# A change to a kernel

A Trainium2 kernel in raw Bass. Each change is traced through the code before it is run; then its result is given, and at the end why.

## The inputs

From the reference program:

~~~python
D_MODEL = 1024
BATCH = 1
SEQ = 512
DEPTH = 1
GRID_W = 64
D_CONV = 512
CONV_K = 31
NA_HEADS = 8
NA_HEAD_DIM = 64
D_NA = NA_HEADS * NA_HEAD_DIM
D_IN = 2 * D_CONV + 3 * D_NA
D_MIX = D_CONV + D_NA
WIN_H = 8
WIN_W = 16
QB = WIN_W
KBW = 2 * WIN_W
N_COL_BLOCKS = GRID_W // QB
N_EXPERTS = 32
TOP_K = 4
D_FF = D_MODEL
SWIGLU_LIMIT = 7.0
SWIGLU_ALPHA = 1.702
MOE_BLOCK = 128
EPS = 1e-5
kernel_name = "hybrid_conformer_conv_natten2d_moe_encoder"
_drawn_inputs = setup_inputs
def setup_inputs(seed: int = 0) -> dict:
    key = jax.random.key(seed)
    ks = jax.random.split(key, 22)
    def nrm(k, shape, scale):
        return jax.random.normal(k, shape, jnp.float32) * scale
    return {
        "x": nrm(ks[0], (BATCH, SEQ, D_MODEL), 1.0),
        "g_mix": 1.0 + nrm(ks[1], (DEPTH, D_MODEL), 0.02),
        "w_in": nrm(ks[2], (DEPTH, D_MODEL, D_IN), D_MODEL ** -0.5),
        "b_in": nrm(ks[3], (DEPTH, D_IN), 0.01),
        "conv_w": nrm(ks[4], (DEPTH, CONV_K, D_CONV), CONV_K ** -0.5),
        "conv_b": nrm(ks[5], (DEPTH, D_CONV), 0.01),
        "ln_g": 1.0 + nrm(ks[6], (DEPTH, D_CONV), 0.02),
        "ln_b": nrm(ks[7], (DEPTH, D_CONV), 0.01),
        "rpb": nrm(ks[8], (DEPTH, NA_HEADS, 2 * WIN_H - 1, 2 * WIN_W - 1), 0.02),
        "w_out": nrm(ks[9], (DEPTH, D_MIX, D_MODEL), D_MIX ** -0.5),
        "b_out": nrm(ks[10], (DEPTH, D_MODEL), 0.01),
        "g_ffn": 1.0 + nrm(ks[11], (DEPTH, D_MODEL), 0.02),
        "w_router": nrm(ks[12], (DEPTH, D_MODEL, N_EXPERTS), D_MODEL ** -0.5),
        "b_router": nrm(ks[13], (DEPTH, N_EXPERTS), 0.01),
        "w_gate": nrm(ks[14], (DEPTH, N_EXPERTS, D_MODEL, D_FF), D_MODEL ** -0.5),
        "b_gate": nrm(ks[15], (DEPTH, N_EXPERTS, D_FF), 0.01),
        "w_up": nrm(ks[16], (DEPTH, N_EXPERTS, D_MODEL, D_FF), D_MODEL ** -0.5),
        "b_up": nrm(ks[17], (DEPTH, N_EXPERTS, D_FF), 0.01),
        "w_down": nrm(ks[18], (DEPTH, N_EXPERTS, D_FF, D_MODEL), D_FF ** -0.5),
        "b_down": nrm(ks[19], (DEPTH, N_EXPERTS, D_MODEL), 0.01),
        "g_final": 1.0 + nrm(ks[20], (D_MODEL,), 0.02),
    }
def setup_inputs(seed=0):
    import zlib
    import numpy as np
    out = dict(_drawn_inputs(seed))
    spreads = {}
    factors = {'ln_b': 4.794,
     'rpb': 4.608,
     'b_gate': 8.0,
     'b_up': 8.0,
     'b_down': 8.0,
     'g_final': 8.702,
     'b_in': 2.667}
    for name, (base, spread) in spreads.items():
        noise = np.random.default_rng([zlib.crc32(name.encode()), seed]).standard_normal(out[name].shape)
        drawn = base * np.exp(spread * noise) if base else spread * noise
        out[name] = __import__('jax').numpy.asarray(drawn.astype(out[name].dtype))
    for name, factor in factors.items():
        out[name] = (out[name] * factor).astype(out[name].dtype)
    return out
~~~

## The kernel

This version passes the check below. Parts that the changes do not touch are left out, as marked.

~~~python
import numpy as np
import concourse.bass as bass
from concourse import mybir
from contextlib import ExitStack
F32 = mybir.dt.float32
F32R = mybir.dt.float32r
BF16 = mybir.dt.bfloat16
I32 = mybir.dt.int32
U32 = mybir.dt.uint32
ALU = mybir.AluOpType
ACT = mybir.ActivationFunctionType
AX = mybir.AxisListType
P = 128
SEQ, D_MODEL = 512, 1024
# ... lines 15 to 21 left out
N_EXPERTS, TOP_K, D_FF = 32, 4, 1024
# ... lines 23 to 25 left out
KD = D_MODEL // P
# ... lines 27 to 32 left out
SMALL = CAP // 2
# ... lines 34 to 38 left out
NJ = NQ * TOP_K
UNITS = 7
PIECES, PIECE = 12, 2048
KPP = PIECE // D_MODEL
# ... lines 43 to 48 stand in the diff
def encoder_kernel(nc, x, g_mix, w_in, b_in, conv_w, conv_b, ln_g, ln_b, rpb, w_out, b_out,
                   g_ffn, w_router, b_router, w_gate, b_gate, w_up, b_up, w_down, b_down,
                   g_final, out):
    ctx = ExitStack()
    with ctx:
        def sem(name):
            return ctx.enter_context(nc.semaphore(name))
# ... lines 56 to 59 left out
        def area(name, shape, dt=F32):
            at = free[0]
# ... lines 62 to 66 left out
        def over(name, at, word, shape, dt=F32R):
# ... lines 68 to 79 left out
        w_raw = [over(f"w_raw{i}", *piece_at[i], [P, PIECE], F32) for i in range(PIECES)]
        w_low = [over(f"w_low{i}", *piece_at[i], [P, PIECE]) for i in range(PIECES)]
        bias_gu = over("bias_gu", v_at, 1024, [P, D_MODEL])
        bias_d = over("bias_d", a_at, 1024, [P, D_MODEL])
        xT_high = over("xT_high", k_at, 0, [P, 2, 4 * CAP])
        xT_low = over("xT_low", k_at, 1024, [P, 2, 4 * CAP])
        x0T_high = over("x0T_high", m_at, 1024, [P, 2, 4 * CAP])
        x0T_low = over("x0T_low", m_at, 2048, [P, 2, 4 * CAP])
        hT_high = over("hT_high", m_at, 2048, [P, 2, 4 * CAP])
        hT_low = over("hT_low", m_at, 3072, [P, 2, 4 * CAP])
        xS = over("xS", k_at, 0, [P, KD, 2, SMALL])
        hS = over("hS", m_at, 2048, [P, KD, 2, SMALL])
        fold_g = over("fold_g", t_at, 0, [SMALL, D_MODEL])
        fold_u = over("fold_u", q_at, 0, [SMALL, D_MODEL])
        fold_d = over("fold_d", m_at, 1024, [SMALL, D_MODEL])
# ... lines 95 to 105 left out
        before = area_m[:, 1792:1920]
# ... lines 107 to 123 left out
        def split_parts(g):
            if g >= 16:
                ks = slice(2 * (g - 16), 2 * (g - 16) + 2)
                return unit(5)[:, ks, :], v_high[:, ks, :], win_low[4][:, ks, :]
            place, c = groups[g]
            cols = slice(c * P, (c + 1) * P)
            high = glu_high[:, g % 4] if g < 8 else q0_high[:, :, :] if g == 8 else (q_high, k_high)[place - 3][:, c]
# ... lines 131 to 188 left out
        first_slot, pos_i, slot = (over(name, t_at, 2048 + NJ * i, [P, NJ], I32)
# ... lines 190 to 193 left out
        earlier = area_t[:, 2128 + 4 * NJ:2128 + 4 * NJ + 64].rearrange("p (n a b) -> p n a b", n=NQ, a=TOP_K)
# ... lines 195 to 198 left out
        key_col, n_below, not_first, is_small, place_2, place = (area_k[:, 96 + i:97 + i] for i in range(6))
# ... lines 200 to 209 left out
        sel_gate = over("sel_gate", mean_at, 0, [P, CAP])
        sel_up = over("sel_up", v_at, 0, [P, CAP])
        half_gate = over("half_gate", v_at, 640, [P, CAP])
        half_up = over("half_up", v_at, 768, [P, CAP])
# ... lines 214 to 221 left out
        small = sb("small", [P, 24])
# ... lines 223 to 237 left out
        pair = [ctx.enter_context(nc.psum_tensor(f"pair{i}", [P, 1024], F32)) for i in range(4)]
        bank = [pair[i // 2][:, 512 * (i % 2):512 * (i % 2 + 1)] for i in range(8)]
# ... lines 240 to 242 left out
        raw_piece = [sem(f"raw_piece{i}") for i in range(PIECES)]
# ... lines 244 to 322 left out
        xg_transposed = sem("xg_transposed")
        high_ready = sem("high_ready")
        low_ready = sem("low_ready")
        piece_used = sem("piece_used")
        sel_in_ready = sem("sel_in_ready")
        gate_rows_ready = sem("gate_rows_ready")
        gate_rows_turned = sem("gate_rows_turned")
        gate_cols_ready = sem("gate_cols_ready")
        late_gates_ready = sem("late_gates_ready")
        late_rows_known = sem("late_rows_known")
# ... lines 333 to 346 left out
        xT_high_ready = sem("xT_high_ready")
        xT_low_ready = sem("xT_low_ready")
        silu_done = sem("silu_done")
        u_limited = sem("u_limited")
# ... lines 351 to 353 left out
        hT_low_ready = sem("hT_low_ready")
        y_ready = sem("y_ready")
        y_stored = sem("y_stored")
# ... lines 357 to 373 left out
        def piece_src(i, e):
            return w_rows[i // 4][e, :, (i % 4) * PIECE:(i % 4 + 1) * PIECE]
# ... lines 376 to 382 left out
        OUT_BANKS = ((0, 1), (2, 3), (4, 6), (5, 7))
# ... lines 384 to 387 left out
        MEAN_AT, CENTRE_AT, SQUARE_AT, BOUT_AT, TURN_AT = 16, 19, 20, 23, 23
# ... lines 389 to 392 left out
        def turned_at(i, behind):
            at = [10, TURN_AT, 26, 34]
# ... lines 395 to 397 left out
        def _(sp):
            for n in range(NQ):
                sp.dma_start(h[:, n, :], x_blocks[n]).then_inc(x_loaded[n], 16)
            sp.dma_start(stage[0:20, 0, :], b_in[0].rearrange("(c p) -> c p", p=P)).then_inc(stage_loaded, 16)
            sp.dma_start(stage[0:CONV_K * CC, 1, :],
                         conv_w[0].rearrange("k (c p) -> (k c) p", p=P)).then_inc(stage_loaded, 16)
            for n in range(NQ):
                sp.wait_ge(x_loaded[n], 16)
            for i, col in enumerate((1, 0, 2, 3, 4)):
                sp.dma_start(unit(1 + i), win_v[:, :, col * HALF:(col + 1) * HALF]).then_inc(win_loaded[i], 16)
            spare = y_rows[LATE * CAP:, :].rearrange("(p i) (j f) -> p (i j) f", p=CAP, f=HALF)
            sp.wait_ge(zeros_ready, 1)
            sp.dma_start(spare, zeros[0:CAP].unsqueeze(1).to_broadcast([CAP, spare.shape[1], spare.shape[2]])).then_inc(y_stored, 16)
            sp.wait_ge(rpb_tile_loaded, 16)
            for c in range(QB):
                sp.dma_start(rpb_pad[c], rpb_tile[:, :]).then_inc(rpb_stored, 16)
            sp.wait_ge(rpb_stored, 16 * QB)
            copy_size = (HEADS * RPB_H + 1) * RPB_PITCH
            for pair in range(HEADS // 2):
                if pair:
                    sp.wait_ge(tables_ready, 8 * pair)
                for r in range(N_ROWS):
# ... lines 420 to 422 left out
                    sp.dma_start(raw_bias[r::N_ROWS, :, :], src).then_inc(raw_loaded, 16)
                if pair == 0:
                    halves = y_rows[0:LATE * CAP, :].rearrange("(m s i) (j f) -> (i j) m s f", s=4, i=SMALL, f=HALF)[:, :, 2, :]
                    sp.dma_start(halves, zeros.unsqueeze(1).to_broadcast([P, LATE // 2, HALF])).then_inc(halves_zeroed, 16)
            def load(i, e):
                sp.dma_start(w_raw[i][:, :], piece_src(i, e)).then_inc(raw_piece[i], 16)
            sp.wait_ge(proj_done, 12)
            sp.dma_start(unit(1), wout_v[:, :, HALF:]).then_inc(wout_loaded[1], 16)
            sp.wait_ge(proj_done, 20)
            sp.dma_start(unit(6), wout_v[:, :, 0:HALF]).then_inc(wout_loaded[0], 16)
            sp.dma_start(bout_raw, bass.AP(b_out.tensor, b_out.offset, [[0, 64], [1, D_MODEL]])).then_inc(bout_loaded, 16)
            for i in range(3):
                load(i, 0)
            sp.wait_ge(wout_done, 2 * NQ)
            for i in range(3, 5):
                load(i, 0)
# ... lines 439 to 445 stand in the diff
                load(i, e)
# ... lines 447 to 467 stand in the diff
            trips = sp.value_load(n_ovf[0:1, 0:1], min_val=0, max_val=MAX_OVERFLOW)
            with sp.If(trips > 0):
                sp.wait_ge(late_added, NQ)
                with sp.Fori(0, trips) as t:
                    e = sp.value_load(ovf_exp[0:1, bass.ds(t, 1)], min_val=0, max_val=N_EXPERTS - 1)
                    for i in range(PIECES):
                        reload(i, e, EXTRA_BASE - PIECES + PIECES * t + i)
            for n in range(NQ):
                sp.wait_ge(final_ready, n + 1)
                sp.dma_start(out_blocks[n], out_tile[n]).then_inc(out_stored, 16)
            sp.wait_ge(out_stored, 16 * NQ)
        @block.gpsimd
        def _(pool):
# ... lines 481 to 484 left out
            g.memset(before, 1.0).then_inc(consts_ready, 1)
# ... lines 486 to 497 left out
            g.tensor_copy(before_b[:, :], before).then_inc(consts_ready, 1)
# ... lines 499 to 535 left out
            def expert_at(b):
                return pool.value_load(order[0:1, bass.ds(b, 1)], min_val=0, max_val=N_EXPERTS - 1)
# ... lines 538 to 599 left out
        def _(act):
# ... lines 601 to 619 left out
            def win_high_part(g):
                loaded, high, _ = split_parts(g)
# ... lines 622 to 664 left out
            def wout_high_part(p):
                half, c = WOUT_PARTS[p]
                act.wait_ge(wout_loaded[half], 16)
                ks = slice(2 * c, 2 * c + 2)
# ... lines 669 to 717 left out
            def high_part(i, b, at):
                act.wait_ge(raw_piece[i], 16 * (b + 1))
                if not (isinstance(at, int) and at < HIGH_RING):
                    act.wait_ge(piece_used, at - AHEAD)
                s.copy(w_high[:, i % HIGH_RING, :], w_raw[i][:, :]).then_inc(high_ready, 1)
# ... lines 723 to 756 left out
            def high_last(c, at):
                act.wait_ge(raw_piece[UP + c], 16 * (N_EXPERTS + 1))
                act.wait_ge(piece_used, at - AHEAD)
                s.copy(w_high[:, (DOWN + c) % HIGH_RING, :], w_raw[UP + c][:, :]).then_inc(high_ready, 1)
# ... lines 761 to 775 left out
            s.copy(bias_d[:, :], bias_stage).then_inc(bias_high, 1)
            def rows_out(b, at, unstored=0):
                act.wait_ge(y_stored, 16 * (b + 1 - unstored))
                act.wait_ge(piece_used, at)
                s.copy(y_sb[0:CAP, :], pair[2][0:CAP, :]).then_inc(y_ready, 1)
                act.wait_ge(y_ready, b + 1 - unstored)
                act.dma_start(y_rows[bass.ds(b * CAP, CAP), :], y_sb[0:CAP, :]).then_inc(y_stored, 16)
            def rows_out_small(b, count):
                act.wait_ge(folded, count)
                s.copy(y_sb[SMALL:CAP, :], pair[2][SMALL:CAP, :]).then_inc(y_ready, 1)
                act.wait_ge(y_ready, b + 1)
                act.dma_start(y_rows[bass.ds(b * CAP + SMALL, SMALL), :], y_sb[SMALL:CAP, :]).then_inc(y_stored, 16)
            def fold_copy(to, of, at):
                act.wait_ge(piece_used, at)
                s.copy(to[:, :], of[0:SMALL, :]).then_inc(fold_copied, 1)
            def late_high_part(i, at, of):
                act.wait_ge(piece_used, at)
                s.activation(late_high[i][:, :], of[:, :], ACT.Identity, scale=row_gate[:, i:i + 1]).then_inc(late_high_ready, 1)
            def silu(b, at):
                act.wait_ge(piece_used, at)
                if not (isinstance(b, int) and b == 0):
                    act.wait_ge(h_tok_ready, b)
                s.activation(g_silu, pair[0][0:CAP, :], ACT.Silu, scale=SWIGLU_ALPHA).then_inc(silu_done, 1)
            def silu_small(b, count):
                act.wait_ge(folded, count)
                s.activation(g_silu[SMALL:, :], pair[0][SMALL:CAP, :], ACT.Silu, scale=SWIGLU_ALPHA).then_inc(silu_done, 1)
            def turned():
                return pair[3][:, :].rearrange("p (b t) -> p b t", b=2)[:, :, 0:4 * CAP]
            def turned_small():
                return pair[3][:, :].rearrange("p (k t) -> p k t", k=KD)[:, :, SMALL:CAP]
# ... lines 806 to 833 stand in the diff
                    if i == 2:
# ... lines 835 to 850 stand in the diff
                    if i + AHEAD < DOWN:
                        high_part(i + AHEAD, j + 1, base + i + AHEAD)
                    elif i + AHEAD < PIECES:
                        high_part(i + AHEAD, j, base + i + AHEAD)
                    else:
# ... lines 856 to 867 stand in the diff
                high_part(at % DOWN, at // DOWN, at)
                if i == UP:
                    silu(0, UP)
                    xS_part(1)
            act_even(0, 0)
            with act.Fori(0, N_EXPERTS // 2 - 2) as jj:
# ... lines 874 to 880 stand in the diff
            act.wait_ge(hT_low_ready, N_EXPERTS)
            late_high_part(1, EXTRA_BASE, pair[0])
            act.wait_ge(overflow_ready, 2)
            trips = act.value_load(n_ovf[0:1, 0:1], min_val=0, max_val=MAX_OVERFLOW)
            with act.If(trips > 0):
                act.wait_ge(late_added, NQ)
                xT_high_part(N_EXPERTS)
                with act.Fori(0, trips) as t:
                    base, b = PIECES * t + EXTRA_BASE, t + N_EXPERTS
                    for i in range(DOWN):
                        high_extra(i, t, base + i)
                    silu(b, base + UP)
                    for i in range(DOWN, PIECES):
# ... lines 894 to 904 left out
        def _(dve):
# ... lines 906 to 933 left out
            for n in range(NQ + 1):
# ... lines 935 to 940 left out
                if n:
# ... lines 942 to 945 left out
                    for half, high_done in enumerate((xnT_dve, xnT_act)):
                        dve.wait_ge(high_done, n)
                        ks = slice(4 * half, 4 * half + 4)
# ... lines 949 to 956 left out
            def win_low_part(g):
                loaded, high, low = split_parts(g)
# ... lines 959 to 1043 left out
            def wout_low_part(p):
                half, c = WOUT_PARTS[p]
                ks = slice(2 * c, 2 * c + 2)
# ... lines 1047 to 1111 left out
            def low_part(i, at):
                dve.wait_ge(high_ready, at + 1)
                v.tensor_tensor(w_low[i][:, :], w_raw[i][:, :], w_high[:, i % HIGH_RING, :].bitcast(F32),
                                ALU.subtract).then_inc(low_ready, 1)
            low_part(0, 0)
            dve.wait_ge(bias_high, 2)
            v.tensor_tensor(bias_gu[32:64, :], bias_stage[32:64, :], bias_gu[32:64, :].bitcast(F32),
                            ALU.subtract).then_inc(bias_split, 1)
            v.scalar_tensor_tensor(bias_gu[96:128, :], bias_stage[96:128, :], 1.0, bias_gu[96:128, :].bitcast(F32),
                                   ALU.add, ALU.subtract).then_inc(bias_split, 1)
# ... lines 1122 to 1144 left out
            def low_last(c, at):
                dve.wait_ge(high_ready, at + 1)
                v.tensor_tensor(w_low[UP + c][:, :], w_raw[UP + c][:, :], w_high[:, (DOWN + c) % HIGH_RING, :].bitcast(F32),
                                ALU.subtract).then_inc(low_ready, 1)
# ... lines 1149 to 1153 left out
            def wide(ap, n):
                return ap.unsqueeze(2).to_broadcast([ap.shape[0], ap.shape[1], n])
            def across(ap, n):
                return ap.unsqueeze(1).to_broadcast([ap.shape[0], n, ap.shape[1]])
# ... lines 1158 to 1165 stand in the diff
            then(v.tensor_tensor(exp_1h, across(iota_f[:, 0:N_EXPERTS], NJ), wide(place_j[:, :], N_EXPERTS), ALU.is_equal))
            with nc.allow_low_precision(reason="zeros and ones"):
                v.tensor_reduce(chosen[:, :, :], exp_1h.rearrange("p (n j) e -> p n e j", j=TOP_K), AX.X, ALU.add).then_inc(chosen_ready, 1)
            dve.wait_ge(chosen_ready, 1)
# ... lines 1170 to 1190 left out
            v.tensor_scalar(sorted_rhs[:, 2, :], iota_f[:, 0:N_EXPERTS], place, c_flt[:, 2:3], ALU.is_equal, ALU.mult).then_inc(sorted_ready, 1)
# ... lines 1192 to 1264 left out
            def split_down_bias():
                dve.wait_ge(bias_high, 3)
                v.tensor_tensor(bias_d[32:64, :], bias_stage[32:64, :], bias_d[32:64, :].bitcast(F32),
                                ALU.subtract).then_inc(bias_split, 1)
            def dense_gates():
# ... lines 1270 to 1277 left out
                v.tensor_tensor(gate_rows[:, :, 64:96], gate_row, gate_rows[:, :, 0:32].bitcast(F32),
                                ALU.subtract).then_inc(gate_rows_ready, 1)
            def hT_low_part(b, high=hT_high, low=hT_low):
                dve.wait_ge(hT_high_ready, b + 1)
                v.scalar_tensor_tensor(low[:, :, :], turned(), 1.0 / SWIGLU_ALPHA, high[:, :, :].bitcast(F32),
                                       ALU.mult, ALU.subtract).then_inc(hT_low_ready, 1)
            def limit_up(b, at):
                dve.wait_ge(piece_used, at)
                v.tensor_scalar(u_lim, pair[1][0:CAP, :], SWIGLU_LIMIT + 1.0, 1.0 - SWIGLU_LIMIT,
                                ALU.min, ALU.max).then_inc(u_limited, 1)
            def hidden(b):
                dve.wait_ge(u_limited, b + 1)
                dve.wait_ge(silu_done, b + 1)
                if not (isinstance(b, int) and b == 0):
                    dve.wait_ge(h_transposed, b)
                v.scalar_tensor_tensor(h_tok, g_silu, SILU_TOP, u_lim, ALU.min, ALU.mult).then_inc(h_tok_ready, 1)
# ... lines 1294 to 1301 stand in the diff
                                       ALU.mult, ALU.subtract).then_inc(hT_low_ready, 1)
            def limit_up_small(b, count):
                dve.wait_ge(folded, count)
                v.tensor_scalar(u_lim[SMALL:, :], pair[1][SMALL:CAP, :], SWIGLU_LIMIT + 1.0, 1.0 - SWIGLU_LIMIT,
                                ALU.min, ALU.max).then_inc(u_limited, 1)
            def hidden_small(b):
                dve.wait_ge(u_limited, b + 1)
                dve.wait_ge(silu_done, b + 1)
# ... lines 1310 to 1351 stand in the diff
                n_ranked[0] += 1
                ins.then_inc(rank_step, 1)
                dve.wait_ge(rank_step, n_ranked[0])
            def order_experts():
# ... lines 1356 to 1372 left out
            for i in range(DOWN):
                at = i + AHEAD
# ... lines 1375 to 1386 left out
                if i == 4:
                    dve.wait_ge(bias_split, 3)
                    dve.wait_ge(gate_rows_turned, 1)
                    v.tensor_copy(gate_cols[:, :, :], bank[4].rearrange("p (n t) -> p n t", n=NQ)).then_inc(gate_cols_ready, 1)
# ... lines 1391 to 1393 left out
            def know(ins):
                known[0] += 1
                ins.then_inc(late_rows_known, 1)
                dve.wait_ge(late_rows_known, known[0])
            def late_onehots():
                know(v.tensor_reduce(row_gate, bank[5][:, COLS:COLS + 4].rearrange("p (b s) -> p b s", b=2), AX.X, ALU.add))
                know(v.tensor_copy(row_tok, tok_tab[:, LATE:N_EXPERTS]))
                for n in range(NQ):
                    know(v.tensor_scalar(row_tile[:, :, n], row_tok, -float(n * P), None, ALU.add))
                dve.wait_ge(silu_done, 1)
                v.tensor_tensor(late_1h[:, :, :, :].rearrange("p b n t -> p (b n) t"), across(iota_f[:, :], 2 * NQ),
                                wide(row_tile.rearrange("p b n -> p (b n)"), P), ALU.is_equal).then_inc(late_1h_ready, 1)
            def add_row(k):
                r, n = row_order[k]
                i = n * TOP_K + r
                dve.wait_ge(rows_back[k % ROW_SEMS], 16 * (k // ROW_SEMS + 1))
                if k:
                    dve.wait_ge(combined, k)
# ... lines 1412 to 1423 stand in the diff
                v.scalar_tensor_tensor(late_low[i][:, :], of[:, :], row_gate[:, i:i + 1], late_high[i][:, :].bitcast(F32),
                                       ALU.mult, ALU.subtract).then_inc(late_low_ready, 1)
            late_low_part(0, pair[2])
            for k in range(5, 9):
                add_row(k)
            late_low_part(1, pair[0])
# ... lines 1430 to 1432 left out
            late_sum = [pair[1], pair[2], pair[3], pair[0]]
# ... lines 1434 to 1465 left out
        def _(pe):
# ... lines 1467 to 1490 left out
            for g in range(16):
# ... lines 1492 to 1498 left out
                _, high, low = split_parts(g)
# ... lines 1500 to 1548 left out
            def project_attn(n):
# ... lines 1550 to 1553 left out
                for half in range(2):
                    to = bank[OUT_BANKS[n][half]][:, :]
# ... lines 1556 to 1560 left out
            def project_conv(n):
# ... lines 1562 to 1564 left out
                for half in range(2):
                    to = bank[OUT_BANKS[n][half]][:, :]
# ... lines 1567 to 1660 left out
            def transpose_x(b):
                pe.wait_ge(xg_loaded, 16 * (b + 1))
                for k in range(KD):
                    last = t.transpose(bank[6 + k // 4][:, (k % 4) * CAP:(k % 4 + 1) * CAP], xg[0:CAP, k::KD],
                                       ident[0:CAP, 0:CAP])
                last.then_inc(xg_transposed, 1)
            def transpose_h(b):
                pe.wait_ge(h_tok_ready, b + 1)
                for k in range(KD):
# ... lines 1670 to 1679 stand in the diff
                        hi, lo = w_high[:, i % HIGH_RING, cols], w_low[i][:, cols]
                        t.matmul(to[half], tok_high, hi, start=(opens and kk == 0), stop=False)
# ... lines 1682 to 1691 stand in the diff
                        t.matmul(to[half], rows, w_high[:, i % HIGH_RING, cols], start=(opens and kk == 0), stop=False)
                        last = t.matmul(to[half], rows, w_low[i][:, cols], start=False, stop=(k == KD - 1))
                last.then_inc(piece_used, 1)
            def fold(rows, to, count):
                pe.wait_ge(fold_copied, count)
                for half in range(2):
                    last = t.matmul(to[half], shift_down[:, :], rows[:, half * HALF:(half + 1) * HALF], start=False, stop=True,
                                    skip_group_check=True)
                last.then_inc(folded, 1)
            def turn_gates():
                pe.wait_ge(gate_rows_ready, 1)
                for n in range(NQ):
                    last = t.transpose(bank[4][:, n * P:(n + 1) * P], gate_rows[:, n, :].bitcast(F32), ident[:, :])
                last.then_inc(gate_rows_turned, 1)
            def add_bias(to, sel, rows):
# ... lines 1707 to 1746 stand in the diff
                    pe.wait_ge(late_rows_known, 1)
# ... lines 1748 to 1775 stand in the diff
            turn_gates()
            up(0, UP, high=x0T_high, low=x0T_low, between=lambda: transpose_x(1))
            pe_even(0, 0)
            with pe.Fori(0, N_EXPERTS // 2 - 2) as jj:
                pe_odd(2 * jj + 1)
                pe_even(2 * jj + 2, jj + 1)
            pe_odd(N_EXPERTS - 3)
            gate(N_EXPERTS - 1, TAIL - PIECES, turn=N_EXPERTS - 2, fold_down=3 * (N_EXPERTS // 2 - 1))
            up(N_EXPERTS - 1, TAIL - PIECES + UP)
            down(N_EXPERTS - 2, TAIL - PIECES + DOWN, turn=N_EXPERTS - 1)
            pe.wait_ge(silu_done, N_EXPERTS)
            down(N_EXPERTS - 1, TAIL, place=UP, to=G_TO, high=xT_high, low=xT_low)
# ... lines 1788 to 1800 left out
            pe.wait_ge(u_limited, N_EXPERTS)
# ... lines 1802 to 1841 left out
~~~

## The check

Each version is built for the chip and then run in the instruction-level simulator with its race detector on. The run must end, and the outputs must be finite and agree with the reference within bounds. A version can fail by a data race, a semaphore race, a deadlock, NaN or inf, wrong values, a read of memory that it has not written, or a refusal by the build. The simulator fills memory that was never written with NaN and refuses most reads of bytes that still belong to an earlier tile. The race detector takes semaphore waits and drains, with what follows from them, as order. Queue order serves between TensorE's matmuls and transposes, except in the row-tile case below; on another engine it does not order a compute instruction's write after an earlier compute instruction's read, whatever the distance. It also counts as data races, when nothing orders them, two engines on one PSUM bank and 32-partition quadrant, reads included; two matmuls from different row tiles of one tiling mode into one bank and quadrant; and two Pool instructions in which different Q7 cores both read or both write the same 16 partitions, the cores being counted from each operand's start partition. A wait on an engine's compute instruction covers its earlier compute instructions. Most reads of SBUF or PSUM bytes last written under another tensor's name are refused, padding included.

## Change 1, to the kernel above

~~~diff
--- before.py
+++ after.py
@@ -43,6 +43,8 @@
 HIGH_RING = 4
 AHEAD = HIGH_RING - 1
 GATE, UP, DOWN = 0, 4, 8
+ORDER = (0, 1, 2, 3, 4, 5, 8, 9, 6, 7, 10, 11)
+X_FIRST, UP_DONE = 7, 10
 SILU_TOP = float(SWIGLU_ALPHA * SWIGLU_LIMIT / (1.0 + np.exp(-SWIGLU_ALPHA * SWIGLU_LIMIT)))
 TAIL = 8 + PIECES * (N_EXPERTS - 1)
 EXTRA_BASE = PIECES * N_EXPERTS
@@ -439,7 +441,7 @@
             sp.wait_ge(xn2_stored, 16 * NQ)
             sp.wait_ge(xn2_transposed, 2 * NQ)
             sp.wait_ge(xg_loaded, 16)
-            for i in (5, 6, 7, 8, 9, 11):
+            for i in (5, 6, 7, 11):
                 load(i, 0)
             def reload(i, e, at):
                 sp.wait_ge(piece_used, at + 1)
@@ -447,21 +449,29 @@
             def expert_at(b):
                 return sp.value_load(order[0:1, bass.ds(b, 1)], min_val=0, max_val=N_EXPERTS - 1)
             sp.wait_ge(order_ready, 1)
+            def load_for(slot, e, before):
+                part = ORDER[slot]
+                sp.dma_start(w_raw[slot][:, :], piece_src(part, e if part < DOWN else before)).then_inc(raw_piece[slot], 16)
             second = expert_at(1)
+            for i in (8, 9):
+                load_for(i, second, 0)
             for i in range(GATE, DOWN):
                 if i == UP:
                     sp.wait_ge(overflow_ready, 2)
                     sp.wait_ge(gate_rows_ready, 1)
                     load(10, 0)
-                reload(i, second, i)
-            with sp.Fori(0, N_EXPERTS - 2) as j:
+                sp.wait_ge(piece_used, i + 1)
+                load_for(i, second, 0)
+            with sp.Fori(0, N_EXPERTS - 3) as j:
+                before = expert_at(j + 1)
                 e = expert_at(j + 2)
-                for i in range(DOWN):
-                    reload(i, e, PIECES * j + 8 + i)
-                e = expert_at(j + 1)
-                for i in range(DOWN, PIECES):
-                    reload(i, e, PIECES * j + 8 + i)
+                for i in range(PIECES):
+                    sp.wait_ge(piece_used, PIECES * j + 8 + i + 1)
+                    load_for(i, e, before)
+            before = expert_at(N_EXPERTS - 2)
             final = expert_at(N_EXPERTS - 1)
+            for i in range(PIECES):
+                reload(i, final if i < DOWN else before, PIECES * (N_EXPERTS - 3) + 8 + i)
             for c in range(4):
                 sp.wait_ge(piece_used, PIECES * (N_EXPERTS - 2) + 8 + UP + c + 1)
                 sp.dma_start(w_raw[UP + c][:, :], piece_src(DOWN + c, final)).then_inc(raw_piece[UP + c], 16)
@@ -806,28 +816,33 @@
             def hS_part(b):
                 act.wait_ge(h_transposed, b + 1)
                 s.mul(hS[:, :, 1, :], turned_small(), 1.0 / SWIGLU_ALPHA).then_inc(hT_high_ready, 1)
-            def xS_part(b):
+            def xS_part(b, ks=slice(0, KD), incs=2):
                 act.wait_ge(xg_transposed, b + 1)
-                s.copy(xS[:, :, 1, :], turned_small()).then_inc(xT_high_ready, 1)
+                s.copy(xS[:, ks, 1, :], turned_small()[:, ks, :]).then_inc(xT_high_ready, incs)
             def hT_high_part(b, into=hT_high):
                 act.wait_ge(h_transposed, b + 1)
                 s.mul(into[:, :, :], turned(), 1.0 / SWIGLU_ALPHA).then_inc(hT_high_ready, 1)
             def xT_high_part(b, into=xT_high):
                 act.wait_ge(xg_transposed, b + 1)
-                s.copy(into[:, :, :], turned()).then_inc(xT_high_ready, 1)
-            def act_even(j, h, last=False):
+                s.copy(into[:, :, :], turned()).then_inc(xT_high_ready, 2)
+            def x_half(b, second, small, up_done=None):
+                act.wait_ge(xg_transposed, b + 1)
+                if second:
+                    act.wait_ge(piece_used, up_done)
+                if small:
+                    ks = slice(KD // 2 * second, KD // 2 * (second + 1))
+                    s.copy(xS[:, ks, 1, :], turned_small()[:, ks, :]).then_inc(xT_high_ready, 1)
+                else:
+                    s.copy(xT_high[:, second, :], turned()[:, second, :]).then_inc(xT_high_ready, 1)
+            def act_even(j, h):
                 base = PIECES * j + 8
                 for i in range(PIECES):
-                    if last and i == DOWN + 2:
-                        hT_high_part(N_EXPERTS - 1, xT_high)
                     if i + AHEAD < DOWN:
                         high_part(i + AHEAD, j + 1, base + i + AHEAD)
                     elif i + AHEAD < PIECES:
                         high_part(i + AHEAD, j, base + i + AHEAD)
-                    elif not last:
+                    else:
                         high_part(i + AHEAD - PIECES, j + 2, base + i + AHEAD)
-                    else:
-                        high_last(i + AHEAD - PIECES, base + i + AHEAD)
                     if i == 0 and not (isinstance(j, int) and j == 0):
                         act.wait_ge(y_stored, 16 * j)
                         fold_copy(fold_d, pair[2], base)
@@ -835,16 +850,36 @@
                         hT_high_part(j)
                     if i == 3 and not (isinstance(j, int) and j == 0):
                         rows_out_small(j - 1, 3 * h)
-                    if last and i == UP:
-                        silu(j + 1, base + UP)
-                    if not last and i == UP:
+                    if i == UP:
                         act.wait_ge(h_tok_ready, j + 1)
                         fold_copy(fold_g, pair[0], base + UP)
-                    if not last and i == UP + 2:
+                    if i == X_FIRST:
+                        x_half(j + 2, 0, False)
+                    if i == X_FIRST + 1:
                         silu_small(j + 1, 3 * h + 1)
-                    if not last and i == DOWN:
-                        fold_copy(fold_u, pair[1], base + DOWN)
-                        xT_high_part(j + 2)
+                    if i == UP_DONE:
+                        fold_copy(fold_u, pair[1], base + UP_DONE)
+                        x_half(j + 2, 1, False, base + UP_DONE)
+            def act_last(j, h):
+                base = PIECES * j + 8
+                for i in range(PIECES):
+                    if i == DOWN + 2:
+                        hT_high_part(N_EXPERTS - 1, xT_high)
+                    if i + AHEAD < DOWN:
+                        high_part(i + AHEAD, j + 1, base + i + AHEAD)
+                    elif i + AHEAD < PIECES:
+                        high_part(i + AHEAD, j, base + i + AHEAD)
+                    else:
+                        high_last(i + AHEAD - PIECES, base + i + AHEAD)
+                    if i == 0:
+                        act.wait_ge(y_stored, 16 * j)
+                        fold_copy(fold_d, pair[2], base)
+                    if i == 2:
+                        hT_high_part(j)
+                    if i == 3:
+                        rows_out_small(j - 1, 3 * h)
+                    if i == UP:
+                        silu(j + 1, base + UP)
             def act_odd(j, turn_small=True):
                 base = PIECES * j + 8
                 for i in range(PIECES):
@@ -856,12 +891,14 @@
                         high_part(i + AHEAD - PIECES, j + 2, base + i + AHEAD)
                     if i == 0:
                         rows_out(j - 1, base)
-                    if i == 2:
+                    if i == 3:
                         hS_part(j)
                     if i == UP:
                         silu(j + 1, base + UP)
-                    if i == DOWN:
-                        (xS_part if turn_small else xT_high_part)(j + 2)
+                    if i == X_FIRST:
+                        x_half(j + 2, 0, turn_small)
+                    if i == UP_DONE:
+                        x_half(j + 2, 1, turn_small, base + UP_DONE)
             xT_high_part(0, x0T_high)
             for i in range(DOWN):
                 at = i + AHEAD
@@ -874,7 +911,7 @@
                 act_odd(2 * jj + 1)
                 act_even(2 * jj + 2, jj + 1)
             act_odd(N_EXPERTS - 3, turn_small=False)
-            act_even(N_EXPERTS - 2, N_EXPERTS // 2 - 1, last=True)
+            act_last(N_EXPERTS - 2, N_EXPERTS // 2 - 1)
             act.wait_ge(y_stored, 16 * (LATE + 1))
             late_high_part(0, TAIL, pair[2])
             high_last(3, TAIL + 3)
@@ -1158,8 +1195,8 @@
             def turned():
                 return pair[3][:, :].rearrange("p (b t) -> p b t", b=2)[:, :, 0:4 * CAP]
             def xT_low_part(b, high=xT_high, low=xT_low):
-                dve.wait_ge(xT_high_ready, b + 1)
-                v.tensor_tensor(low[:, :, :], turned(), high[:, :, :].bitcast(F32), ALU.subtract).then_inc(xT_low_ready, 1)
+                dve.wait_ge(xT_high_ready, 2 * b + 2)
+                v.tensor_tensor(low[:, :, :], turned(), high[:, :, :].bitcast(F32), ALU.subtract).then_inc(xT_low_ready, 2)
             dve.wait_ge(route_step, NQ)
             dve.wait_ge(ss2_ready, NQ)
             then(v.tensor_copy(place_j[:, :].rearrange("p (n j) -> p n j", j=TOP_K), top_idx[:, :, 0:TOP_K]))
@@ -1294,8 +1331,17 @@
             def turned_small():
                 return pair[3][:, :].rearrange("p (k t) -> p k t", k=KD)[:, :, SMALL:CAP]
             def xS_low_part(b):
-                dve.wait_ge(xT_high_ready, b + 1)
-                v.tensor_tensor(xS[:, :, 0, :], turned_small(), xS[:, :, 1, :].bitcast(F32), ALU.subtract).then_inc(xT_low_ready, 1)
+                dve.wait_ge(xT_high_ready, 2 * b + 2)
+                v.tensor_tensor(xS[:, :, 0, :], turned_small(), xS[:, :, 1, :].bitcast(F32), ALU.subtract).then_inc(xT_low_ready, 2)
+            def x_low_half(b, second, small):
+                dve.wait_ge(xT_high_ready, 2 * b + 1 + second)
+                if small:
+                    ks = slice(KD // 2 * second, KD // 2 * (second + 1))
+                    v.tensor_tensor(xS[:, ks, 0, :], turned_small()[:, ks, :], xS[:, ks, 1, :].bitcast(F32),
+                                    ALU.subtract).then_inc(xT_low_ready, 1)
+                else:
+                    v.tensor_tensor(xT_low[:, second, :], turned()[:, second, :], xT_high[:, second, :].bitcast(F32),
+                                    ALU.subtract).then_inc(xT_low_ready, 1)
             def hS_low_part(b):
                 dve.wait_ge(hT_high_ready, b + 1)
                 v.scalar_tensor_tensor(hS[:, :, 0, :], turned_small(), 1.0 / SWIGLU_ALPHA, hS[:, :, 1, :].bitcast(F32),
@@ -1310,42 +1356,49 @@
                 dve.wait_ge(h_transposed, b)
                 v.scalar_tensor_tensor(h_tok[SMALL:, :], g_silu[SMALL:, :], SILU_TOP, u_lim[SMALL:, :],
                                        ALU.min, ALU.mult).then_inc(h_tok_ready, 1)
-            def dve_odd(j, turn_small=True):
+            def dve_odd(j, h, turn_small=True):
+                base = PIECES * j + 8
+                for i in range(PIECES):
+                    low_part((i + AHEAD) % PIECES, base + i + AHEAD)
+                    if i == 0:
+                        limit_up_small(j, 3 * h + 2)
+                    if i == 1:
+                        hidden_small(j)
+                    if i == 3:
+                        hS_low_part(j)
+                    if i == X_FIRST:
+                        x_low_half(j + 2, 0, turn_small)
+                    if i == UP_DONE:
+                        limit_up(j + 1, base + UP_DONE)
+                        hidden(j + 1)
+                        x_low_half(j + 2, 1, turn_small)
+            def dve_even(j):
                 base = PIECES * j + 8
                 for i in range(PIECES):
                     low_part((i + AHEAD) % PIECES, base + i + AHEAD)
                     if i == 2:
-                        hS_low_part(j)
-                    if i == DOWN:
-                        limit_up(j + 1, base + DOWN)
-                        (xS_low_part if turn_small else xT_low_part)(j + 2)
-                    if i == DOWN + 1:
-                        hidden(j + 1)
-            def dve_even(j, h, last=False):
+                        hT_low_part(j)
+                    if i == X_FIRST:
+                        x_low_half(j + 2, 0, False)
+                    if i == UP_DONE:
+                        x_low_half(j + 2, 1, False)
+                    if isinstance(j, int) and j == 0 and i == 4:
+                        late_onehots()
+            def dve_last(j):
                 base = PIECES * j + 8
                 for i in range(PIECES):
                     if i + AHEAD < PIECES:
                         low_part(i + AHEAD, base + i + AHEAD)
-                    elif not last:
-                        low_part(i + AHEAD - PIECES, base + i + AHEAD)
                     else:
                         low_last(i + AHEAD - PIECES, base + i + AHEAD)
                     if i == 2:
                         hT_low_part(j)
-                    if last and i == DOWN:
+                    if i == DOWN:
                         limit_up(j + 1, base + DOWN)
                         hidden(j + 1)
-                    if last and i == DOWN + 1:
+                    if i == DOWN + 1:
                         hT_low_part(j + 1, xT_high, xT_low)
-                    if not last and i == DOWN:
-                        xT_low_part(j + 2)
-                    if not last and i == DOWN + 2:
-                        limit_up_small(j + 1, 3 * h + 2)
-                    if not last and i == DOWN + 3:
-                        hidden_small(j + 1)
-                    if isinstance(j, int) and j == 0 and i == 4:
-                        late_onehots()
-                    if last and i in ROW_AT:
+                    if i in ROW_AT:
                         add_row(ROW_AT[i])
             n_ranked = [0]
             def ranked(ins):
@@ -1412,12 +1465,12 @@
                 v.scalar_tensor_tensor(h[:, n, :], row_buf[k % ROW_BUFS], gate_of_rank[:, i:i + 1], h[:, n, :],
                                        ALU.mult, ALU.add).then_inc(combined, 1)
             ROW_AT = {0: 0, 4: 1, 6: 2, 7: 3, DOWN + 2: 4}
-            dve_even(0, 0)
+            dve_even(0)
             with dve.Fori(0, N_EXPERTS // 2 - 2) as jj:
-                dve_odd(2 * jj + 1)
-                dve_even(2 * jj + 2, jj + 1)
-            dve_odd(N_EXPERTS - 3, turn_small=False)
-            dve_even(N_EXPERTS - 2, N_EXPERTS // 2 - 1, last=True)
+                dve_odd(2 * jj + 1, jj)
+                dve_even(2 * jj + 2)
+            dve_odd(N_EXPERTS - 3, N_EXPERTS // 2 - 2, turn_small=False)
+            dve_last(N_EXPERTS - 2)
             low_last(3, TAIL + 3)
             def late_low_part(i, of):
                 dve.wait_ge(late_high_ready, i + 1)
@@ -1670,10 +1723,10 @@
                     last = t.transpose(bank[6 + k // 4][:, (k % 4) * CAP:(k % 4 + 1) * CAP], h_tok[:, k::KD],
                                        ident[0:CAP, 0:CAP])
                 last.then_inc(h_transposed, 1)
-            def piece(i, at, high, low, to, opens=False):
+            def piece(i, at, high, low, to, opens=False, part=None):
                 pe.wait_ge(low_ready, at + 1)
                 for kk in range(KPP):
-                    k = KPP * (i % 4) + kk
+                    k = KPP * (i % 4 if part is None else part) + kk
                     tok_high, tok_low = (m[:, k // 4, (k % 4) * CAP:(k % 4 + 1) * CAP] for m in (high, low))
                     for half in range(2):
                         cols = slice(kk * D_MODEL + half * HALF, kk * D_MODEL + (half + 1) * HALF)
@@ -1682,10 +1735,10 @@
                         t.matmul(to[half], tok_high, lo, start=False, stop=False)
                         last = t.matmul(to[half], tok_low, hi, start=False, stop=(k == KD - 1))
                 last.then_inc(piece_used, 1)
-            def piece_small(i, at, both, to, opens=False):
+            def piece_small(i, at, both, to, part, opens=False):
                 pe.wait_ge(low_ready, at + 1)
                 for kk in range(KPP):
-                    k = KPP * (i % 4) + kk
+                    k = KPP * part + kk
                     rows = both[:, k, :, :].rearrange("p a t -> p (a t)")
                     for half in range(2):
                         cols = slice(kk * D_MODEL + half * HALF, kk * D_MODEL + (half + 1) * HALF)
@@ -1707,40 +1760,32 @@
                 for half in range(2):
                     t.matmul(to[half], sel[:, :], rows[:, half * HALF:(half + 1) * HALF], start=True, stop=False)
             G_TO, U_TO, D_TO = ([bank[i][0:CAP, :], bank[i + 1][0:CAP, :]] for i in (0, 2, 4))
-            def gate(b, base, turn=None, high=xT_high, low=xT_low, between=None, fold_down=None, small=False):
+            def gate(b, base, turn=None, high=xT_high, low=xT_low, between=None, fold_down=None):
                 pe.wait_ge(sel_in_ready, b + 1)
                 if not (isinstance(b, int) and b == 0):
                     pe.wait_ge(silu_done, b)
                 else:
                     pe.wait_ge(route_step, NQ + 14)
                     pe.wait_ge(table_ready, 1)
-                add_bias(G_TO, half_gate if small else sel_gate, bias_gu)
-                pe.wait_ge(xT_low_ready, b + 1)
+                add_bias(G_TO, sel_gate, bias_gu)
+                pe.wait_ge(xT_low_ready, 2 * b + 2)
                 for i in range(4):
-                    if small:
-                        piece_small(GATE + i, base + i, xS, G_TO)
-                    else:
-                        piece(GATE + i, base + i, high, low, G_TO)
+                    piece(GATE + i, base + i, high, low, G_TO)
                     if i == 1 and fold_down is not None:
                         fold(fold_d, D_TO, fold_down)
                     if i == 1 and turn is not None:
                         transpose_h(turn)
                     if i == 1 and between is not None:
                         between()
-            def up(b, base, high=xT_high, low=xT_low, between=None, fold_gate=None, small=False):
+            def up(b, base, high=xT_high, low=xT_low, between=None):
                 if not (isinstance(b, int) and b == 0):
                     pe.wait_ge(u_limited, b)
-                add_bias(U_TO, half_up if small else sel_up, bias_gu)
+                add_bias(U_TO, sel_up, bias_gu)
                 for i in range(4):
-                    if small:
-                        piece_small(UP + i, base + i, xS, U_TO)
-                    else:
-                        piece(UP + i, base + i, high, low, U_TO)
-                    if i == 1 and fold_gate is not None:
-                        fold(fold_g, G_TO, fold_gate)
+                    piece(UP + i, base + i, high, low, U_TO)
                     if i == 1 and between is not None:
                         between()
-            def down(b, base, place=DOWN, to=D_TO, turn=None, unstored=0, high=hT_high, low=hT_low, fold_up=None, small=False):
+            def down(b, base, place=DOWN, to=D_TO, turn=None, unstored=0, high=hT_high, low=hT_low):
                 pe.wait_ge(hT_low_ready, b + 1)
                 if isinstance(b, int) and b == 0:
                     pe.wait_ge(gate_cols_ready, 1)
@@ -1748,28 +1793,70 @@
                 elif to is D_TO:
                     pe.wait_ge(y_ready, b - unstored)
                 for i in range(4):
-                    if small:
-                        piece_small(place + i, base + i, hS, to, opens=(i == 0))
-                    else:
-                        piece(place + i, base + i, high, low, to, opens=(i == 0))
-                    if i == 1 and fold_up is not None:
-                        fold(fold_u, U_TO, fold_up)
+                    piece(place + i, base + i, high, low, to, opens=(i == 0))
                     if i == 1 and turn is not None:
                         transpose_h(turn)
+            def free_for_gate(b):
+                pe.wait_ge(sel_in_ready, b + 1)
+                pe.wait_ge(silu_done, b)
+            def free_for_down(b):
+                pe.wait_ge(hT_low_ready, b + 1)
+                if isinstance(b, int) and b == 0:
+                    pe.wait_ge(gate_cols_ready, 1)
+                    pe.wait_ge(late_rows_known, 1)
+                else:
+                    pe.wait_ge(y_ready, b)
             def pe_even(j, h):
                 base = PIECES * j + 8
-                gate(j + 1, base, turn=j, small=True, fold_down=None if isinstance(j, int) and j == 0 else 3 * h)
-                up(j + 1, base + UP, small=True, fold_gate=3 * h + 1)
+                free_for_gate(j + 1)
+                add_bias(G_TO, half_gate, bias_gu)
+                for i in range(4):
+                    if i % 2 == 0:
+                        pe.wait_ge(xT_low_ready, 2 * (j + 1) + 1 + i // 2)
+                    piece_small(i, base + i, xS, G_TO, i)
+                    if i == 1 and not (isinstance(j, int) and j == 0):
+                        fold(fold_d, D_TO, 3 * h)
+                    if i == 1:
+                        transpose_h(j)
+                pe.wait_ge(u_limited, j + 1)
+                add_bias(U_TO, half_up, bias_gu)
+                for i in range(2):
+                    piece_small(4 + i, base + 4 + i, xS, U_TO, i)
                 pe.wait_ge(hT_low_ready, j + 1)
                 transpose_x(j + 2)
-                down(j, base + DOWN, fold_up=3 * h + 2)
+                free_for_down(j)
+                for i in range(2):
+                    piece(6 + i, base + 6 + i, hT_high, hT_low, D_TO, opens=(i == 0), part=i)
+                    if i == 0:
+                        fold(fold_g, G_TO, 3 * h + 1)
+                for i in range(2):
+                    piece_small(8 + i, base + 8 + i, xS, U_TO, 2 + i)
+                for i in range(2):
+                    piece(10 + i, base + 10 + i, hT_high, hT_low, D_TO, part=2 + i)
+                fold(fold_u, U_TO, 3 * h + 2)
             def pe_odd(j):
                 base = PIECES * j + 8
-                gate(j + 1, base, turn=j)
-                up(j + 1, base + UP)
+                free_for_gate(j + 1)
+                add_bias(G_TO, sel_gate, bias_gu)
+                for i in range(4):
+                    if i % 2 == 0:
+                        pe.wait_ge(xT_low_ready, 2 * (j + 1) + 1 + i // 2)
+                    piece(i, base + i, xT_high, xT_low, G_TO, part=i)
+                    if i == 2:
+                        transpose_h(j)
+                pe.wait_ge(u_limited, j + 1)
+                add_bias(U_TO, sel_up, bias_gu)
+                for i in range(2):
+                    piece(4 + i, base + 4 + i, xT_high, xT_low, U_TO, part=i)
                 pe.wait_ge(hT_low_ready, j + 1)
                 transpose_x(j + 2)
-                down(j, base + DOWN, small=True)
+                free_for_down(j)
+                for i in range(2):
+                    piece_small(6 + i, base + 6 + i, hS, D_TO, i, opens=(i == 0))
+                for i in range(2):
+                    piece(8 + i, base + 8 + i, xT_high, xT_low, U_TO, part=2 + i)
+                for i in range(2):
+                    piece_small(10 + i, base + 10 + i, hS, D_TO, 2 + i)
             transpose_x(0)
             pe.wait_ge(bias_split, 2)
             gate(0, 0, high=x0T_high, low=x0T_low, between=table)
~~~

### Trace

1. Hunks in order.
- Constants: `ORDER`, `X_FIRST = 7` and `UP_DONE = 10`.
- SP: slots 8 and 9 are first filled with expert 1's up parts. The loop has 29 trips and a natural-order tail. It touches `w_raw` and `raw_piece`.
- ACT: `x_half` splits the x copy into two increments of `xT_high_ready`. `act_even`, `act_last` and `act_odd` move folds, `hS_part` and x copies.
- DVE: `x_low_half` counts `xT_low_ready` by halves. `hidden_small` moves into the next odd pass, and the `limit_up`, `hidden`, x order changes at i = 10.
- PE: `piece` and `piece_small` take `part`. Passes run gate, half up, transpose_x, half down, half up, half down. The x wait in the gate is split in two. Banks are G 0-1, U 2-3, D 4-5 and turning 6-7.

2. Are the right weights in the slots? Pass j has base 12j+8.
- In pass 0, slots 0-5 hold expert 1's parts 0-5, slots 6 and 7 hold expert 0's parts 8 and 9, slots 8 and 9 hold expert 1's parts 6 and 7, and slots 10 and 11 hold expert 0's parts 10 and 11.
- `load_for(i, second, 0)`, `load(10, 0)` and, for slot 11, `load(i, 0)` give exactly this, and `pe_even` uses slot 6+i with `part=i` for down and 8+i with 2+i for up.
- SP trip 0 waits for `piece_used` 9 on slot 0 and loads `order[2]`; its down parts come from `order[1]`. A middle trip, 14, does the same for passes 14 to 15. Trip 28 prepares pass 29.
- The tail waits for 12*29+8+i+1 and loads parts in natural order for pass 30, whose `gate`, `up` and `down` use natural order. This closes.

3. Do raw counts fit? `high_part` asks 16*(b+1). In pass 0, slots 3-7 need 32 (initial load plus one) and slots 8-11 need 16, with one load each. Ring slot i%4 is reused after `piece_used >= at-3`, and base is a multiple of 4, so the position is stable. The PE consumes `at` in increasing order, which matches `low_ready`.

4. Can the new x overwrite the old too soon? The `turned_small` view has 1024/8 = 128 columns per k, and transposes place k at `(k % 4) * CAP`, so CAP is 128 and SMALL 64. `xS` k 0-3 occupies words 0-511, the same as `xT_high[:, 0, :]`; k 4-7 matches half 1. The first half is copied after `xg_transposed`, and `transpose_x(j + 2)` follows piece 5, the last user of k 0-3. The second half waits `piece_used >= base + 10`, so pieces 8 and 9 are complete. DVE's low halves follow the ACT counts. Closed.

5. Do the doubled counts work? `xT_high_part(0)` gives 2 and `xS_part(1)` gives 4. For b = 2, the first half gives 5 = 2b+1 and the second 6. The last, b = 31, gives 64, which `gate(N_EXPERTS - 1, ...)` asks as `2 * b + 2`. The Trainium skill's overview speaks of compute semaphores counting by 1, and here single instructions add 2; whether the builder minds is not shown. The thresholds themselves are met.

6. Folds. Pass 0 makes counts 1 (gate) and 2 (up); pass 2 makes 3, 4, 5. `dve_odd(1, 0)` waits for 2, `dve_odd(3, 1)` for 5, and `dve_odd(29, 14)` for 44, made in pass 28. `silu_small` waits for 3h+1, which the PE makes after piece 6, while ACT has already issued high parts up to 11. No cycle. `fold_u` is copied after `piece_used >= base+10` and added after piece 11, whose high part was issued at i = 8. No cycle either.

7. Other waits. In `pe_odd`, `transpose_h(j)` needs `hidden_small(j)`, which DVE reaches at i = 1 after `folded`, `u_limited` and `silu_done`. PE needs only low parts base+0 to base+2 before it, issued by then. `hS_part` at i = 3 follows a transpose after piece 2; ACT needs only `piece_used >= base+3` before that. This closes without a deadlock.

8. Who still reads banks 6 and 7 when the next h is transposed into them? Both transposes write `bank[6 + k // 4]`. In the previous pass, ACT and DVE read the turned x in two halves; half 1 lies in bank 7. In `pe_odd` the call stands at `if i == 2`, after the wait at i = 2 for `2 * (j + 1) + 2`, so DVE's second half is complete. In `pe_even` it stands at `if i == 1`, when only `2 * (j + 1) + 1`, the first half, has been waited for.

9. Does something else cover that read? Take pass 2 (base 32), where x belongs to expert 3. The DVE reader is `x_low_half(3, 1, True)`, in `dve_odd(1)` at i = 10. DVE's order there is:
- `low_part(1, 33)`, making `low_ready` 34;
- `limit_up(2, 30)`, making `u_limited` 3;
- `hidden(2)`, making `h_tok_ready` 3;
- `x_low_half(3, 1, True)`, reading bank 7 and making `xT_low_ready` 8;
- at i = 11, `low_part(2, 34)`, making `low_ready` 35.

PE before `transpose_h(2)` waits for `sel_in_ready` 4, `silu_done` 3, `xT_low_ready` 7, `low_ready` 33 and 34, `fold_copied` 3 and `h_tok_ready` 3. Every printed DVE increment among these precedes the reader. `low_ready` 35 is awaited only by piece 2, after the transpose.

10. Is there an indirect path? `fold_copied` 3 comes from ACT in `act_even(2, 1)` at i = 0. That covers ACT's own half copy of expert 3, which it issued earlier. But ACT's printed waits between the two are on `raw_piece`, `piece_used` and `y_stored`, none raised by the DVE reader. ACT waits for `h_tok_ready` only at i = 4, and `h_tok_ready` 3 precedes the reader anyway. SP's reloads wait for `piece_used`. The Pool lines behind `sel_in_ready` are left out, so that path cannot be read; the printed lines offer no cover.

11. What does this give? PE writes [128, 128] transposes into bank 7 while DVE may read `turned_small()[:, 4:8, :]` on the same partitions and the same columns 64-127. The Trainium skill's PSUM page says that two engines on one bank and quadrant must be kept apart by a semaphore, and that the hardware does not arbitrate. Pass 0 is exempt: `xS_low_part(1)` reads everything in one instruction and jumps the count from 2 to 4. The fault first arises in pass 2 and repeats in every even pass up to 28. Pass 30 uses `gate`, which waits for both halves.

12. Remaining places: `hS` and `hT_high` share words, but each is rewritten only after `h_transposed` of the next pass, behind all four down pieces. U and D groups interleave in separate banks with a single opening each. Both are sound.

13. Weighing: the data, counts and progress hold. The missing order between `x_low_half(..., 1, ...)` and `transpose_h` in `pe_even` is structural, in the order graph whatever the timing. A race detector should report bank 7. The remaining doubt is the unseen Pool order behind `sel_in_ready`. The forecast is a data race.

Verdict before the run: it fails with a data race (chance of passing: 13 in 100).

### Result

The version failed with a data race.

~~~text
PsumBankConflict: PSUM bank conflict (core 0): PE WRITE(pair3) and the earlier DVE READ(pair3) both use PSUM bank 7, partitions 0-31, and nothing orders them: the earlier instruction is DVE instruction #527 and engine PE is only synchronized with DVE instructions through #526.
Prior Instruction I-3052 : DVE TensorTensor wait:S[xT_high_ready]>=R[DVE_tmp_3049] out=[dt.float32r@xS_91_set+512:[[1024, 128], [128, 4], [1, 64]]] in=[dt.float32@pair3_set+576:[[1024, 128], [128, 4], [1, 64]], dt.float32@xS_91_set+576:[[1024, 128], [128, 4], [1, 64]]] op=AluOpType.subtract  update:S[xT_low_ready]++1
Current Instruction I-5194 :  PE Matmult out=[dt.float32@pair3_set+512:[[1024, 128], [1, 128]]] in=[dt.float32@ident_146_set:[[128, 128], [1, 128]], dt.float32@area_q_52_set+1028:[[2048, 128], [8, 128]]] start_tensor_calc=True stop_tensor_calc=True is_transpose=True tile_size=(128, 128) tile_position=(0, 0) 
~~~

## Trying a fix

Steps 8 and 9 found this: the reader, DVE #527 on bank 7, matches `x_low_half(..., 1, True)`, and the PE write is `transpose_h(j)` in `pe_even`, synchronized only through #526. The transpose must follow the second-half wait; moving it to `i == 2` reuses that wait, as `pe_odd` does.

~~~diff
--- before.py
+++ after.py
@@ -1817,5 +1817,5 @@
                     if i == 1 and not (isinstance(j, int) and j == 0):
                         fold(fold_d, D_TO, 3 * h)
-                    if i == 1:
+                    if i == 2:
                         transpose_h(j)
                 pe.wait_ge(u_limited, j + 1)
~~~

At `i == 2` the PE has waited for `2 * (j + 1) + 2`, which also covers the ACT copy that DVE awaited. ACT and DVE stop for h at i = 2 only after supplying parts through base+5, for which ACT needs `piece_used` base+2; piece 2 can therefore finish, and no cycle arises. `fold_d` stays at `i == 1`. No count or space changes. A later fault, hidden by this early stop or resting on unprinted overlays, is the remaining risk. Chance of passing: 84 in 100.

The patched version passed the check.

The run confirms that `transpose_h(j)` behind the `i == 2` wait removes the conflict; the patched version was not run on a chip. The patch cures the fault. It gives up one placement: in every even pass from 0 to 28, pass 0 included, the transposes now follow piece 2 instead of piece 1; pass 30 runs `gate` and is unchanged. Another mend keeps the call at `i == 1` and puts a wait for `2 * (j + 1) + 2` directly before it.

## Why change 1 failed

Before the change, `gate` waited for one increment covering the whole x before any piece, so a transpose at `i == 1` could not meet a reader of x.

The deciding rule is in the check and the Trainium skill's PSUM page: two engines on one bank and quadrant need a semaphore. On a chip nothing arbitrates, so an overlap can return wrong data, and an early transpose can replace x before the subtraction.

The trace in hindsight. Steps 8 and 9 decided it, and they hold. Step 10 left open the Pool lines behind `sel_in_ready`; the message settles that they give no cover, since the PE is synchronized only through #526. Step 5 left open whether the builder minds increments of 2; the patched version keeps them, so the build and simulator accept them, while the chip is not run. Step 11's exemption of pass 0 agrees with the printed body of `xS_low_part`; its call for expert 1 is among the lines left out. No second fault was named.

To carry over. When one completion count is split into halves so that a consumer can start early, check every later overwrite of the source buffer that relied on the old full wait, here the next transpose into the same PSUM bank, and find which wait now covers the second half's reader. In PSUM this extends to any later access by another engine to the same bank and quadrant, even a read or other columns.
